# A change to a kernel

A Trainium2 kernel in raw Bass. Each change is traced through the code before it is run; then its result is given, and at the end why.

## The inputs

From the reference program:

~~~python
D_MODEL = 1024
BATCH = 1
SEQ = 512
DEPTH = 2
DEC_BATCH = 1
DEC_SEQ = 256
PAST_LEN = 128
N_META = 16
BLOCK = 128
WINDOW = 128
N_HEADS = 8
N_KV_HEADS = 2
GQA_GROUP = N_HEADS // N_KV_HEADS
HEAD_DIM = 64
Q_DIM = N_HEADS * HEAD_DIM
KV_DIM = N_KV_HEADS * HEAD_DIM
POOL_DIM = D_MODEL // 2
POOL_WINDOWS = (2, 4, 8, 16)
N_POOL_GROUPS = len(POOL_WINDOWS)
POOL_GROUP = POOL_DIM // N_POOL_GROUPS
IN_DIM = Q_DIM + 2 * KV_DIM + POOL_DIM
MIX_DIM = Q_DIM + POOL_DIM
N_FOURIER_GROUPS = 4
FOURIER_GROUP = D_MODEL // N_FOURIER_GROUPS
D_FF = 2816
N_EVEN = (DEPTH + 1) // 2
N_ODD = DEPTH // 2
EPS = 1e-6
NEG_INF = -1e30
kernel_name = "hybrid_bidir_swa_pool_fnet_encoder"
_drawn_inputs = setup_inputs
def setup_inputs(seed: int = 0) -> dict:
    key = jax.random.key(seed)
    ks = jax.random.split(key, 20)
    f32 = jnp.float32
    def nrm(k, shape, scale):
        return jax.random.normal(k, shape, f32) * scale
    def gain(k, shape):
        return 1.0 + 0.02 * jax.random.normal(k, shape, f32)
    return {
        "x_prompt": nrm(ks[0], (BATCH, SEQ, D_MODEL), 1.0),
        "x_sample": nrm(ks[1], (DEC_BATCH, DEC_SEQ, D_MODEL), 1.0),
        "meta_tokens": nrm(ks[2], (N_META, D_MODEL), 1.0),
        "norm_ffn1": gain(ks[3], (DEPTH, D_MODEL)),
        "ffn1_w_gate": nrm(ks[4], (DEPTH, D_MODEL, D_FF), D_MODEL ** -0.5),
        "ffn1_w_up": nrm(ks[5], (DEPTH, D_MODEL, D_FF), D_MODEL ** -0.5),
        "ffn1_w_down": nrm(ks[6], (DEPTH, D_FF, D_MODEL), D_FF ** -0.5),
        "norm_mix": gain(ks[7], (DEPTH, D_MODEL)),
        "w_in_ap": nrm(ks[8], (N_EVEN, D_MODEL, IN_DIM), D_MODEL ** -0.5),
        "attn_sink": nrm(ks[9], (N_EVEN, N_HEADS), 0.5),
        "pool_w": nrm(ks[10], (N_EVEN, N_POOL_GROUPS, POOL_GROUP, POOL_GROUP), POOL_GROUP ** -0.5),
        "pool_scale": gain(ks[11], (N_EVEN, POOL_DIM)),
        "w_out_ap": nrm(ks[12], (N_EVEN, MIX_DIM, D_MODEL), MIX_DIM ** -0.5),
        "w_out_fourier": nrm(ks[13], (N_ODD, D_MODEL, D_MODEL), D_MODEL ** -0.5),
        "norm_ffn2": gain(ks[14], (DEPTH, D_MODEL)),
        "ffn2_w_gate": nrm(ks[15], (DEPTH, D_MODEL, D_FF), D_MODEL ** -0.5),
        "ffn2_w_up": nrm(ks[16], (DEPTH, D_MODEL, D_FF), D_MODEL ** -0.5),
        "ffn2_w_down": nrm(ks[17], (DEPTH, D_FF, D_MODEL), D_FF ** -0.5),
        "norm_final": gain(ks[18], (D_MODEL,)),
    }
def setup_inputs(seed=0):
    import zlib
    import numpy as np
    out = dict(_drawn_inputs(seed))
    spreads = {}
    factors = {'norm_ffn1': 5.222,
     'norm_mix': 3.657,
     'attn_sink': 60.352,
     'pool_scale': 5.024,
     'norm_ffn2': 6.078,
     'norm_final': 8.391}
    for name, (base, spread) in spreads.items():
        noise = np.random.default_rng([zlib.crc32(name.encode()), seed]).standard_normal(out[name].shape)
        drawn = base * np.exp(spread * noise) if base else spread * noise
        out[name] = __import__('jax').numpy.asarray(drawn.astype(out[name].dtype))
    for name, factor in factors.items():
        out[name] = (out[name] * factor).astype(out[name].dtype)
    return out
~~~

## The kernel

This version passes the check below. Parts that the changes do not touch are left out, as marked.

~~~python
from contextlib import ExitStack
from dataclasses import dataclass
import numpy as np
import concourse.bass as bass
from concourse import mybir
from concourse.alu_op_type import AluOpType as ALU
P = 128
D_MODEL, D_FF, N_META = 1024, 2816, 16
L_PROMPT, L_SAMPLE = 512 + N_META, 256 + N_META
SEQS = ((0, L_PROMPT), (L_PROMPT, L_SAMPLE))
T = L_PROMPT + L_SAMPLE
TH = T // 2
KD = D_MODEL // P
KP = KD // 2
# ... lines 15 to 21 left out
POOL_W = T + 4 * PAD
ATT_TILES = [(s0, L, t, min(P, L - t)) for s0, L in SEQS for t in range(0, L, P)]
SCORES = 16
HEAD_ORDER = (0, 4, 1, 5, 2, 6, 3, 7)
ATT_ORDER = [3, 6, 1, 2, 0, 5, 4, 7]
END_ROWS = ATT_TILES[ATT_ORDER[-1]][3]
END_KEYS = P + END_ROWS
@dataclass
class AttUnit:
    at: int
    tile: int
    side: int
# ... lines 34 to 49 stand in the diff
FT = [(106, [0, 106, 212, 318, L_PROMPT - 106]), (92, [0, 92, L_SAMPLE - 92])]
FT_TILES = [(SEQS[s][0] + t, FT[s][0], s) for s in range(2) for t in FT[s][1]]
FOLD = [L // 2 + 2 for _, L in SEQS]
NF = sum(FOLD)
GROUP = 256
DCOL = GROUP + 2
MX = 66
# ... lines 57 to 60 left out
FFN_TOKENS = (
# ... lines 62 to 66 left out
FFN_COLS = [sum(n for _, n in bank_runs[0]) for bank_runs in FFN_TOKENS]
# ... lines 68 to 71 left out
CHUNK_OF = [c for c, n in enumerate(CHUNKS) for _ in range(n)]
# ... lines 73 to 88 left out
QUARTER = KP * P
QUARTER_AT = {"A11": 0, "A21": QUARTER, "A12": 2 * QUARTER, "A22": 3 * QUARTER}
NS = 6
# ... lines 92 to 94 left out
N_IN = 10
# ... lines 96 to 112 left out
END_PARTS = ((0, 512, N_META), (512, 256, S0 + N_META))
END_TILES = [n // P for _, n, _ in END_PARTS]
W_UNITS = []
# ... lines 116 to 118 left out
GU = [[0] * FF_TILES for _ in range(N_FFN)]
DS = [[[0] * GROUPS for _ in range(PLAIN_CHUNK)] for _ in range(N_FFN)]
DN = [[0] * KD for _ in range(N_FFN)]
KEPT = {}
WIN, WOUT, WF = [], [], []
_next, _holds, _uses = 0, [None] * RING, [0] * RING
def plan_load(what, cols):
# ... lines 126 to 135 left out
    LOADS.append(Load(what, cols, place * QUARTER, place, 16 * _uses[place], over))
    return len(LOADS) - 1
def plan_raw(what, cols, kind="raw"):
    load = plan_load(what, cols)
    LAST_UNIT[load] = len(W_UNITS)
    W_UNITS.append(Unit(kind, {kind: load}, 0, cols))
    return len(W_UNITS) - 1
def plan_strassen(what):
    of = {name: plan_load((*what, name), QUARTER) for name in ("A21", "A11", "A22", "A12")}
    first = len(W_UNITS)
    for n, kind in enumerate(WEIGHT_OF):
        if kind[0] == "S":
            SUM_AT[first + n] = len(SUM_AT) + 1
        else:
            LAST_UNIT[of[kind]] = first + n
        W_UNITS.append(Unit(kind, of, 0, QUARTER))
    for name, kind in (("A11", "S3"), ("A21", "S3"), ("A22", "S1"), ("A12", "S4")):
        LAST_SUM[of[name]] = SUM_AT[first + WEIGHT_OF.index(kind)]
    return first
# ... lines 155 to 170 left out
        for part, k in enumerate(parts_of(CMAX)):
# ... lines 172 to 174 left out
def plan_square(name, first_units, blocks):
    for r in range(blocks):
        first_units.append(len(W_UNITS))
        for half in range(2):
            plan_raw((name, 2 * r + half), QUARTER)
plan_ffn(0)
plan_square("w_in", WIN, N_IN)
OUT_BLOCKS = ((0, 1), (1, 1), (0, 0), (1, 0)) + tuple((m, half) for m in range(2, KD) for half in range(2))
for _m, _half in OUT_BLOCKS:
    WOUT.append(len(W_UNITS))
    plan_raw(("w_out", 2 * _m + _half), QUARTER)
def out_unit(m, half):
    return WOUT[OUT_BLOCKS.index((m, half))]
# ... lines 188 to 199 left out
    for _kind, _at, _cols in (("even", 0, 4 * P), ("raw", 8 * P, P), ("odd", 0, 4 * P)):
# ... lines 201 to 212 left out
LOW_AT = {n: sum(1 for o in LOW_BY_DMA[:i + 1] if o % NS == n % NS) for i, n in enumerate(LOW_BY_DMA)}
# ... lines 214 to 219 left out
for _u in range(N_UNITS):
    _n += _u not in LOW_AT
    LO_AT.append(_n)
# ... lines 223 to 228 left out
FORMS_BEFORE = [sum(4 * KP if g in EARLY else KD + len(SUMS) for g in range(f)) for f in range(N_FFN + 1)]
ADDED_BEFORE = [sum(4 * KP if g in EARLY else len(SUMS) for g in range(f)) for f in range(N_FFN + 1)]
GAINED_BEFORE = [sum(KP if g in EARLY else 1 for g in range(f)) for f in range(N_FFN + 1)]
def block_at(f, m):
    return FORMS_BEFORE[f] + TILES[f].index(m) + 1
def sum_form_at(f, name):
    return FORMS_BEFORE[f] + KD + SUMS.index(name) + 1
def pair_form_at(f, k, name):
    return FORMS_BEFORE[f] + 4 * k + PAIR_FORMS[name]
def added_at(f, name):
    return ADDED_BEFORE[f] + ADD_ORDER.index(name) + 1
def pair_added_at(f, k, name):
    return ADDED_BEFORE[f] + 4 * k + SUMS.index(name) + 1
def strassen_before(J):
    f, j = divmod(J, FF_TILES)
    return sum(FF_TILES - LEADS[g] for g in range(f)) + max(0, j - LEADS[f])
def act_at(f, c, k, name):
    return N_ACT * f + len(ACT_FORMS) * (2 * c + k) + ACT_FORMS.index(name) + 1
def plain_act_at(f, t):
    return N_ACT * f + len(ACT_FORMS) * N_PAIRS + t + 1
def act_sum_at(f, c, k, name):
    return len(ACT_SUMS) * (N_PAIRS * f + 2 * c + k) + ACT_SUMS.index(name) + 1
# ... lines 251 to 267 left out
for _f in range(N_FFN):
    for _j in range(FF_TILES):
        _n += 2 if _j + 1 == FF_TILES else 1
        SCALED_AT.append(_n)
def build(nc, x, gains, sinks, ident_in, alibi_in, alibi_end_in, sink_end_in, edges_in, pool_w_in,
# ... lines 273 to 279 left out
    def scope(tensors):
        own = ExitStack()
        out = [own.enter_context(nc.sbuf_tensor(name, shape, dt)) for name, shape, dt in tensors]
        own.close()
        return out
# ... lines 285 to 288 left out
    h = sb("h", [P, KD, T])
# ... lines 290 to 296 left out
    rstd = sb("rstd", [P, T])
    var = sb("var", [P, KD])
    rstd_tok = sb("rstd_tok", [P, KD])
    WL, XF, AC = NS * QUARTER, 7 * KP * TH, 7 * 2 * TH
    (w_lo, xf_hi, xf_lo, act_hi, act_lo, g0, g1, up, p5) = scope([
# ... lines 302 to 304 left out
        ("g0", [P, T], f32), ("g1", [P, T], f32), ("up", [P, T], f32), ("p5", [P, TH], f32)])
    gate = (g0, g1)
    (w_sum, _, xf32, _, act32, square_g, sum_sq_g) = scope([
# ... lines 308 to 310 left out
        ("square_g", [P, T], f32), ("sum_sq_g", [P, T], f32)])
    (_, plain_hi_act, _, plain_lo_act) = scope([
        ("before_ph", [P, WL + 2 * XF], f32), ("plain_hi_act", [P, CMAX, T], f32r),
        ("fill_ph", [P, AC - CMAX * T], f32), ("plain_lo_act", [P, CMAX, T], f32r)])
    (_, plain_act_h32, _, plain_act) = scope([
        ("before_p32", [P, WL + 2 * XF], f32), ("plain_act_h32", [P, CMAX, T], f32),
        ("fill_p32", [P, AC - CMAX * T], f32), ("plain_act", [P, CMAX, T], f32)])
    (_, square_x1, square_x2, _, sum_sq_x, square_x0) = scope([
        ("before_sq", [P, WL + 5 * KP * TH], f32), ("square_x1", [P, T], f32), ("square_x2", [P, T], f32),
        ("fill_sq", [P, XF - 2 * T], f32), ("sum_sq_x", [P, T], f32), ("square_x0", [P, T], f32)])
    squares_x = (square_x0, square_x1, square_x2)
    (_, kept_hi, _, kept_lo) = scope([
        ("w_lo_k", [P, WL], f32),
# ... lines 324 to 327 left out
    projected = 6 * T + 4 * POOL_W
    rest = 2 * XF - 2 * KD * T - projected - len(ATT_TILES) * P - 2 * (4 + END_KEYS) - 8 - 8 * END_ROWS
    (_, xn_hi, xn_lo, q_sb, k_sb, v_sb, u_pad, v_tok, alibi_end, sink_end, q_end, _, mx_hi, mx_lo) = scope([
        ("w_lo_m", [P, WL], f32),
        ("xn_hi", [P, KD, T], f32r), ("xn_lo", [P, KD, T], f32r),
        ("q_sb", [P, 4, T], f32), ("k_sb", [P, T], f32), ("v_sb", [P, T], f32),
        ("u_pad", [P, 4, POOL_W], f32), ("v_tok", [P, len(ATT_TILES), P], f32),
        ("alibi_end", [P, 2, 4 + END_KEYS], f32), ("sink_end", [P, 8], f32),
        ("q_end", [P, 2, 4, END_ROWS], f32), ("fill_m", [P, rest], f32),
        ("mx_hi", [P, KD, T], f32r), ("mx_lo", [P, KD, T], f32r)])
    (_, prob_t, score) = scope([
        ("w_lo_a", [P, WL], f32),
        ("prob_t", [P, 2, 2, 3, 4, P], f32),
        ("score", [P, SCORES, 1 + KEYS], f32)])
    (_, score_first, row_min, row_sum, rden) = scope([
# ... lines 343 to 348 stand in the diff
        ("before_pool", [P, WL + 2 * XF + 4 * T], f32),
        ("pool_a", [P, POOL_W], f32), ("pool_b", [P, POOL_W], f32),
        ("fill_pool", [P, 3 * T - 2 * POOL_W], f32), ("pool_w", [P, 4, P], f32),
        ("fill_alibi", [P, 5 * T - 4 * P], f32), ("alibi", [P, N_HEADS, 1 + KEYS], f32),
        ("edges", [P, 4, 2, 2, PAD], f32)])
    CS = 2 * (5 * FOLD[0] + 3 * FOLD[1])
    DFT = 4 * DCOL
    (_, y_hi, y_lo, yx_hi, yx_lo, _, fx_hi, fx_lo, cs_hi, cs_lo, pd0_hi, pd0_lo, pd1_hi, pd1_lo, pd2_hi, pd2_lo,
     px_hi, px_lo) = scope([
         ("w_lo_f", [P, WL], f32),
         ("y_hi", [P, 2, 8, DCOL], f32r), ("y_lo", [P, 2, 8, DCOL], f32r),
         ("yx_hi", [P, 8, MX], f32r), ("yx_lo", [P, 8, MX], f32r),
         ("fill_f", [P, 2 * XF - 2 * KD * T - 32 * DCOL - 16 * MX], f32),
         ("fx_hi", [P, KD, T], f32r), ("fx_lo", [P, KD, T], f32r),
# ... lines 363 to 367 left out
    (_, pd3_hi, pd3_lo, _, dft_hi, dft_lo) = scope([
        ("before_pd3", [P, WL + XF + 3 * KP * TH], f32),
        ("pd3_hi", [P, 2, NF], f32r), ("pd3_lo", [P, 2, NF], f32r),
        ("fill_dft", [P, XF - 3 * KP * TH - 4 * NF + 2 * AC + 3 * T + TH - DFT], f32),
        ("dft_hi", [P, 2, DCOL], f32r), ("dft_lo", [P, 2, DCOL], f32r)])
    pd_hi_of, pd_lo_of = (pd0_hi, pd1_hi, pd2_hi, pd3_hi), (pd0_lo, pd1_lo, pd2_lo, pd3_lo)
    banks = ctx.enter_context(nc.psum_tensor("banks", [P, 8, 512], f32))
# ... lines 375 to 409 left out
    in_evac = sem("in_evac")
# ... lines 411 to 436 left out
    def norm_of(stage):
        return NORMS.index(stage)
# ... lines 439 to 442 left out
    def sums_before(i):
        return 7 * i - (1 if i > NORMS.index("mix_1") else 0)
    def norm_of_ffn(f):
        return NORMS.index(("ffn1_0", "ffn2_0", "ffn1_1", "ffn2_1")[f])
    def plain_of(i):
        return (xn_hi, xn_lo) if i == NORMS.index("mix_0") else (fx_hi, fx_lo)
# ... lines 449 to 453 left out
        at = LOADS[u.of[u.kind]].at + u.at
        return raw[:, at:at + u.cols]
    def quarter(u, name):
        at = LOADS[u.of[name]].at
        return raw[:, at:at + QUARTER]
    def table(r, cols, rows=P):
        at = LOADS[TABLES[r]].at
# ... lines 461 to 467 left out
    def token_parts(f):
        out = []
        for half, bank_runs in enumerate(FFN_TOKENS[f]):
            c = 0
            for t, n in bank_runs:
                out.append((half, c, t, n))
# ... lines 474 to 487 left out
    def _(sp):
        def load(n):
            x = LOADS[n]
            for before in x.over:
                if before in TABLES:
                    sp.wait_ge(table_done, TABLES.index(before) + 1)
                if LAST_UNIT.get(before) in LOW_AT:
                    sp.wait_ge(w_hi_done, HI_AT[LAST_UNIT[before]])
                elif before in LAST_UNIT:
# ... lines 497 to 501 left out
        for n, m in enumerate(TILES[0]):
            sp.dma_start(h[:, m, :], x[:, m * T:(m + 1) * T]).then_inc(h_in[m], 16)
# ... lines 504 to 519 left out
        for part, (_, n, t) in enumerate(END_PARTS):
            for m in range(KD):
                sp.wait_ge(y_done, part * KD + m + 1)
                sp.dma_start(y[:, m * T + t:m * T + t + n], h[:, m, t:t + n]).then_inc(y_out, 16)
# ... lines 524 to 528 left out
    q_end_done = sem("q_end_done")
    v_tok_done = sem("v_tok_done")
    score_ps = sem("score_ps")
    score_done = sem("score_done")
# ... lines 533 to 535 left out
    prob_t_done = sem("prob_t_done")
    rden_done = sem("rden_done")
    norm_done = sem("norm_done")
    tile_out = sem("tile_out")
    mix_hi_done = sem("mix_hi_done")
    mix_ready = sem("mix_ready")
# ... lines 542 to 562 left out
        if tile < 5:
            return (2 * tile + part) * FOLD[0]
        return 10 * FOLD[0] + (2 * (tile - 5) + part) * FOLD[1]
    def prob_of(x, j):
        part = prob_t[:, x.at % 2, x.side, j]
        if x.full:
            return part[..., x.head, :]
# ... lines 570 to 576 stand in the diff
    @block.gpsimd
    def _(pool):
        nc.gpsimd.memset(ones[:, :], 1.0).then_inc(setup_done, 1)
        nc.gpsimd.memset(minus_half[:, :], -0.5).then_inc(setup_done, 1)
        nc.gpsimd.memset(var[:, :], 1.0).then_inc(setup_done, 1)
        pool.wait_ge(setup_done, 3)
# ... lines 583 to 599 left out
        def network(f, name):
            first = GU[f][0] + 8
            low_parts(GU[f][0], first)
            power(norm_of(name))
            low_parts(first, DN[f][0] + (2 * KD if f == 1 else 0))
        network(0, "ffn1_0")
        pool.wait_ge(unit_done, WIN[0])
# ... lines 607 to 610 left out
        for g, w in enumerate(POOL_WINDOWS):
            pool.wait_ge(pad_done, 3)
            pool.wait_ge(in_evac, g + 1)
# ... lines 614 to 624 left out
            for side, (a, b) in enumerate((POOL_AT, ends)):
                part = src[:, a:b + PAD].rearrange("p c -> p c")
                for s, at in enumerate((a, b)):
                    last = nc.gpsimd.tensor_tensor(src[:, at:at + PAD], src[:, at:at + PAD],
                                                   edges[:, g, s, side, :], ALU.mult)
                    if not (side and s):
# ... lines 631 to 639 left out
        pool.wait_ge(score_done, sum(x.full for x in UNITS))
        pool.dma_start(mx_lo[:, KP:KD, :], u_low[:, :, 0:T]).then_inc(low_moved, 16)
# ... lines 642 to 660 left out
        for kind, g in CD_ORDER:
            if kind == "cd":
                cd += 1
                pool.wait_ge(cd_done, 8 * cd)
                for (dst, src) in ((yx_hi, y_hi), (yx_lo, y_lo)):
                    for s, (rows, _) in enumerate(FT):
                        c = slice(0, 5) if s == 0 else slice(5, 8)
# ... lines 668 to 676 left out
        for part, n in enumerate(END_TILES):
            pool.wait_ge(end_var, part + 1)
            c = slice(4 * part, 4 * part + n)
            nc.gpsimd.tensor_tensor(rstd_tok[:, c], var[:, c], minus_half[:, c], ALU.pow).then_inc(end_rstd, 1)
    @block.scalar
    def _(act):
        A = nc.scalar
        made = [0]
        def weight_hi(n):
# ... lines 686 to 689 left out
            elif u.kind[0] == "S":
# ... lines 691 to 700 left out
        def weights_to(k, limit=N_UNITS):
            while made[0] < N_UNITS and HI_ORDER[made[0]] < limit and due(HI_ORDER[made[0]]) <= k + HI_AHEAD:
                weight_hi(HI_ORDER[made[0]])
                made[0] += 1
# ... lines 705 to 743 left out
        def form_high(f, name):
# ... lines 745 to 749 left out
            if name == "N4":
                act.wait_ge(unit_done, GU[f][1] + LEAD_OF[1].index("A21") + 1)
# ... lines 752 to 848 left out
        def ffn(f, norm_after):
# ... lines 850 to 936 left out
            elif f == 2:
# ... lines 938 to 947 left out
        def exp_pair(q, first):
            rows = UNITS[4 * q].rows
            k0, k1 = keys_of(UNITS[4 * q].tile)
            for c in (first, first + 1):
                u = 4 * q + c
                act.wait_ge(score_done, u + 1)
                A.activation(score_of(u, 0, 1 + k1 - k0), score_of(u, 0, 1 + k1 - k0), ACT.Exp,
                             bias=row_min[0:rows, q % 2, c:c + 1], scale=-1.0,
                             accum_out=row_sum[0:rows, q % 2, c:c + 1]).then_inc(prob_done, 1)
        def prob_copy(u):
            x = UNITS[u]
            k0, k1 = keys_of(x.tile)
            act.wait_ge(prob_t_ps, u + 1)
            if x.at >= 2 and UNITS[u - 1].at < x.at:
                act.wait_ge(tile_out, x.at - 1)
            n = -(-(k1 - k0) // P)
            A.activation(prob_of(x, slice(0, n)),
                         banks[:, 4 + u % 2, 0:n * P].rearrange("p (j r) -> p j r", r=P)[:, :, 0:x.rows],
                         ACT.Copy).then_inc(prob_t_done, 1)
        def out_hi(at):
            s0, L, t, rows = ATT_TILES[ATT_ORDER[at]]
            act.wait_ge(tile_out, at + 1)
            A.activation(mx_hi[:, 0:4, s0 + t:s0 + t + rows],
                         banks[:, 6 + at % 2, 0:4 * rows].rearrange("p (k r) -> p k r", k=4),
                         ACT.Copy).then_inc(mix_hi_done, 1)
        def values_out():
            at7 = banks[:, 7, :].rearrange("p (i c) -> p i c", i=4)
            act.wait_ge(v_tok_ps, 1)
            A.activation(v_tok[:, 0:4, :], banks[:, 6, :].rearrange("p (i c) -> p i c", i=4), ACT.Copy)\
                .then_inc(v_tok_done, 1)
            act.wait_ge(v_tok_ps, 2)
            A.activation(v_tok[:, 5:7, :], at7[:, 1:3, :], ACT.Copy).then_inc(v_tok_done, 1)
            A.activation(v_tok[0:END_ROWS, 4:8:3, :], at7[0:END_ROWS, 0:4:3, :], ACT.Copy).then_inc(v_tok_done, 1)
# ... lines 981 to 985 left out
        for r in range(N_IN):
            weights_to(WIN[r])
            weights_to(WIN[r] + 1)
            if r in (6, 7):
                pooled_hi(2 * (r - 6))
                pooled_hi(2 * (r - 6) + 1)
            elif r == 8:
# ... lines 993 to 1012 stand in the diff
            weights_to(WOUT[2 * m] + 1)
            if m == KD - 1:
                weights_to(GU[1][0])
            act.wait_ge(out_added, m + 1)
            if m < KD - 1:
                norm_tile(norm_of("ffn2_0"), m)
# ... lines 1019 to 1022 left out
        for kind, g in CD_ORDER:
# ... lines 1024 to 1033 left out
            elif kind == "pd":
# ... lines 1035 to 1051 left out
    def _(dve):
        V = nc.vector
        summed, made = [0], [0]
        def weight_sum(n):
# ... lines 1056 to 1062 left out
            elif u.kind == "S2":
                dve.wait_ge(sum_made, SUM_AT[n - 1])
                ins = V.tensor_tensor(out, w_sum[:, (n - 1) % NS, :], quarter(u, "A11"), ALU.subtract)
            elif u.kind == "S4":
# ... lines 1067 to 1076 left out
        def weights_to(k, limit=N_UNITS):
            while made[0] <= min(k + LO_AHEAD, limit - 1):
                while summed[0] <= min(made[0] - LO_AHEAD + SUM_AHEAD, limit - 1):
                    if W_UNITS[summed[0]].kind[0] == "S":
                        weight_sum(summed[0])
                    summed[0] += 1
                if made[0] not in LOW_AT:
                    weight_lo(made[0])
                made[0] += 1
# ... lines 1086 to 1102 left out
        def plain_lo(i, m):
            dve.wait_ge(xn_hi_done, PLAIN.index(i) * KD + m + 1)
# ... lines 1105 to 1115 left out
        def t1_sum(f):
            first = FFN_TOKENS[f][0][0][0]
            for half, c, t, n in token_parts(f):
                if half:
                    last = V.tensor_tensor(xf32[:, FORM_AT["T1"], :, c:c + n], h[:, 0:KD:2, t:t + n],
                                           h[:, 0:KD:2, first + c:first + c + n], ALU.subtract)
# ... lines 1122 to 1167 left out
        def pair_low(f, m):
# ... lines 1169 to 1177 left out
            if odd:
                dve.wait_ge(t1_gained, GAINED_BEFORE[f] + k + 1)
                dve.wait_ge(form_ready, pair_form_at(f, k, "T1"))
                V.scalar_tensor_tensor(t2, h[:, m, TH:T], g, t2, ALU.mult, ALU.subtract).then_inc(form_added, 1)
# ... lines 1182 to 1196 left out
            else:
                V.tensor_tensor(t2, h[:, m, TH:T], h[:, m, 0:TH], ALU.subtract).then_inc(form_added, 1)
# ... lines 1199 to 1248 left out
        def ffn(f, norm_before, norm_after):
# ... lines 1250 to 1328 left out
            def plain_gate(j, J):
                base, n = plain_bank(j), GU[f][j]
                kinds = LEAD_OF[j]
                dve.wait_ge(unit_done, n + kinds.index("A12") + 1)
                V.tensor_tensor(two(gate[j % 2][:, 0:W]), banks[:, base:base + 2, 0:C], two(rstd[:, 0:W]),
                                ALU.mult).then_inc(scaled, 1)
                dve.wait_ge(unit_done, n + kinds.index("A22") + 1)
# ... lines 1336 to 1383 left out
            def end_diagonal(part):
                dve.wait_ge(end_rstd, part + 1)
                c, n, _ = END_PARTS[part]
# ... lines 1387 to 1391 left out
            def end_scale(part, m):
                i = norm_of("final")
                dve.wait_ge(end_bcast, part + 1)
                _, n, t = END_PARTS[part]
# ... lines 1396 to 1420 left out
            for c, n_tiles in enumerate(CHUNKS):
                for j in range(max(LEADS[f], CHUNK_AT[c]), CHUNK_AT[c] + n_tiles):
# ... lines 1423 to 1432 left out
                    elif after_down:
                        down_adds(c - 1, GROUPS - 1, len(PRODUCTS) - 1)
                    elif j:
# ... lines 1436 to 1496 left out
                    if t == 0 and c:
                        for part in range(GROUPS):
                            for q in range(len(PRODUCTS)):
                                if q:
                                    down_adds(c - 1, part, q - 1)
                                elif part:
# ... lines 1503 to 1506 left out
                                elif part == 0 and q == 2:
                                    up_first(j, J)
                                elif part == 0 and q == 4:
                                    scale_gate(j, S + 1)
                                elif part == 1 and q == 1:
# ... lines 1512 to 1541 left out
            if f == 0:
                variance(norm_after)
        dve.wait_ge(gain_in, 16)
        for n, m in enumerate(TILES[0]):
            norm_tile(0, m)
            if n in (1, 5):
                weights_to(n // 4 - 3)
# ... lines 1549 to 1564 stand in the diff
                    dve.wait_ge(prob_t_ps, u - SCORES + 1)
                if x.full:
                    bias = alibi[0:rows, 4 * UNITS[u].side + UNITS[u].head]
                else:
                    bias = alibi_end[0:rows, UNITS[u].side]
                V.tensor_tensor_reduce(out=score_of(u, 0, 1 + k1 - k0),
                                       in0=banks[0:rows, u % 4, 0:1 + k1 - k0],
                                       in1=bias[:, off:off + 1 + k1 - k0], scale=1.0,
                                       scalar=bias[:, 0:1], op0=ALU.add, op1=ALU.min,
                                       accum_out=row_min[0:rows, q % 2, c:c + 1])\
                    .then_inc(score_done, 1)
        def norm_quad(q):
            rows = UNITS[4 * q].rows
            k0, k1 = keys_of(UNITS[4 * q].tile)
            dve.wait_ge(prob_done, 4 * q + 4)
            V.reciprocal(rden[0:rows, q % 2, :], row_sum[0:rows, q % 2, :]).then_inc(rden_done, 1)
            dve.wait_ge(rden_done, q + 1)
            for c in range(4):
                at = score_of(4 * q + c, 1, 1 + k1 - k0)
                V.tensor_scalar(at, at, rden[0:rows, q % 2, c:c + 1], None, ALU.mult)\
                    .then_inc(norm_done, 1)
        def tile_lo(at):
            s0, L, t, rows = ATT_TILES[ATT_ORDER[at]]
            dve.wait_ge(mix_hi_done, at + 1)
            V.tensor_tensor(mx_lo[:, 0:4, s0 + t:s0 + t + rows],
                            banks[:, 6 + at % 2, 0:4 * rows].rearrange("p (k r) -> p k r", k=4),
                            as32(mx_hi[:, 0:4, s0 + t:s0 + t + rows]),
                            ALU.subtract).then_inc(mix_ready, 1)
        def sinks_in():
# ... lines 1594 to 1596 left out
            V.tensor_scalar(alibi_end[0:4 * END_ROWS, :, 0], sink_end[0:4 * END_ROWS, 0:2], -1.0, None, ALU.mult)\
                .then_inc(sink_set, 1)
            dve.wait_ge(sink_set, 2)
        def pooled_lo(g):
            dve.wait_ge(pool_hi, g + 1)
            sc = gain[:, len(NORMS) * KD + g:len(NORMS) * KD + g + 1]
            V.scalar_tensor_tensor(two(u_low[:, g, 0:T]), slot(2 + g % 2), sc, two(as32(mx_hi[:, KP + g, :])),
                                   ALU.mult, ALU.subtract).then_inc(pool_ready, 1)
# ... lines 1605 to 1610 stand in the diff
                                ALU.mult)
                V.tensor_tensor(u_pad[:, r, PAD + TH:PAD + L_PROMPT], banks[:, 2 * s + 1, 0:cut],
                                rstd[:, TH:L_PROMPT], ALU.mult)
                V.tensor_tensor(u_pad[:, r, POOL_AT[1]:POOL_AT[1] + L_SAMPLE],
                                banks[:, 2 * s + 1, cut:TH], rstd[:, L_PROMPT:T],
                                ALU.mult).then_inc(in_evac, 1)
            elif r < 6:
                dst = v_sb if r == 4 else k_sb
                V.tensor_tensor(two(dst[:, :]), slot(s), two(rstd[:, :]), ALU.mult)\
                    .then_inc(in_evac, 1)
# ... lines 1621 to 1648 stand in the diff
                weights_to(GU[1][0])
                add_square(norm_of("ffn2_0"), KD - 2)
            dve.wait_ge(unit_done, out_done(m))
            V.tensor_tensor(two(h[:, m, :]), banks[:, out_bank(m):out_bank(m) + 2, 0:TH], two(h[:, m, :]), ALU.add)\
                .then_inc(out_added, 1)
            if m < KD - 1:
# ... lines 1655 to 1661 left out
        for kind, g in CD_ORDER:
# ... lines 1663 to 1672 left out
            elif kind == "pd":
# ... lines 1674 to 1685 left out
        for m in range(KD):
# ... lines 1687 to 1689 left out
            for s0, L in SEQS:
                half = L // 2 + 1
                fwd, bwd = h[:, m, s0:s0 + half], h[:, m, s0 + half:s0 + L]
                V.tensor_tensor(fwd, even[:, c0:c0 + half], fwd, ALU.add).then_inc(even_added, 1)
                V.tensor_tensor(bwd, even[:, c0 + half - 2:c0:-1], bwd, ALU.add).then_inc(even_added, 1)
                c0 += L // 2 + 2
# ... lines 1696 to 1701 left out
            for s0, L in SEQS:
                half = L // 2 + 1
                fwd, bwd = h[:, m, s0:s0 + half], h[:, m, s0 + half:s0 + L]
                V.tensor_tensor(fwd, odd[:, c0:c0 + half], fwd, ALU.add)
                last = V.tensor_tensor(bwd, bwd, odd[:, c0 + half - 2:c0:-1], ALU.subtract)
                c0 += L // 2 + 2
# ... lines 1708 to 1713 left out
    def _(pe):
        M = nc.tensor
        def triple(out, lhs, rhs, first, last):
            (a_hi, a_lo), (b_hi, b_lo) = lhs, rhs
            for j, (a, b) in enumerate(((a_hi, b_hi), (a_hi, b_lo), (a_lo, b_hi))):
                ins = M.matmul(out, a, b, start=first and j == 0, stop=last and j == 2)
            return ins
        def token_halves(bank, lhs, rhs_hi, rhs_lo, cols, first, last):
            for j, (a, b) in enumerate(((lhs[0], rhs_hi), (lhs[0], rhs_lo), (lhs[1], rhs_hi))):
                for half in range(2):
                    ins = M.matmul(banks[:, bank + half, 0:cols], a,
                                   b[:, half * cols:(half + 1) * cols],
                                   start=first and j == 0, stop=last and j == 2)
            return ins
        def weights(n, k, rows=P):
            cols = slice(k * P, (k + 1) * P)
# ... lines 1730 to 1736 left out
        def square_block(n, bank, x_hi, x_lo, before=None):
            for kt in range(KD):
                if kt % KP == 0:
                    weights_ready(n + kt // KP)
                if before:
                    before(kt)
                ins = token_halves(bank, weights(n + kt // KP, kt % KP), x_hi[:, kt, :], x_lo[:, kt, :],
                                   TH, kt == 0, kt == KD - 1)
                if kt % KP == KP - 1:
                    ins.then_inc(unit_done, 1)
        def statistics(i):
            pe.wait_ge(sum_done, sums_before(i) + 7)
            pe.wait_ge(setup_done, 3)
            for k in range(KD):
                ins = M.matmul(banks[0:100, STAT, k:k + 1], sums_of(i, 0)[1][:, 100 * k:100 * k + 100], ones[:, 0:1],
                               start=True, stop=True)
            ins.then_inc(stat_done, 1)
        def odd_statistics(part):
# ... lines 1755 to 1761 left out
            for k, (t0, rows, _) in enumerate(FT_TILES):
                ins = M.matmul(banks[0:rows, STAT, k:k + 1], source[:, t0:t0 + rows], ones[:, 0:1],
                               start=part == 0 and k == 0, stop=part == 1, skip_group_check=True)
            if part:
                ins.then_inc(stat_done, 1)
        def broadcast(i):
            pe.wait_ge(diag_done, BCAST_NORMS.index(i) + 1)
            halves = FFN_TOKENS[NORM_FFN.get(NORMS[i], 1)]
            for half, bank_runs in enumerate(halves):
                c = 0
                for t, n in bank_runs:
                    ins = M.matmul(banks[:, AUX + half, c:c + n], ones[0:100, :],
# ... lines 1774 to 1776 left out
        def ffn(f, norm_before):
            C = FFN_COLS[f]
            def product(j, q):
# ... lines 1780 to 1782 left out
                if q == 0 and j > 1 and j - 1 in CHUNK_AT:
                    pe.wait_ge(strassen_added, added_down(down_at(f, CHUNK_OF[j], 0) - 1, PRODUCTS.index("P2"), 1))
# ... lines 1785 to 1842 left out
            def end_broadcast(part):
                pe.wait_ge(end_diag, part + 1)
                c, n, _ = END_PARTS[part]
                M.matmul(banks[:, 2 + part, 0:n], ones[:, :], diag[:, c:c + n], start=True, stop=True)\
                    .then_inc(end_bcast, 1)
            def down_group(c, g):
# ... lines 1849 to 1851 left out
                for q, name in enumerate(PRODUCTS):
                    weights_ready(n0 + q)
                    form, fresh = FORM_OF[q], name in ("P1", "P5", "P2")
                    for mu in range(2):
                        if name == "P1" and d:
                            pe.wait_ge(strassen_added, added_down(d - 1, -1, 1))
                        elif name == "P5" and g == 0:
                            pe.wait_ge(g2_done, S)
                            pe.wait_ge(g1_done, S)
                        elif name == "P5":
                            pe.wait_ge(strassen_added, added_down(d - 1, PRODUCTS.index("P3"), 1))
                        elif name == "P2" and g == 0:
                            pe.wait_ge(up1_done, J)
                        elif name == "P2":
                            pe.wait_ge(strassen_added, added_down(d - 1, PRODUCTS.index("P2"), 1))
                        elif not fresh:
                            read = {"P6": "P1", "P3": "P5", "P7": "P6", "P4": "P7"}[name]
                            pe.wait_ge(strassen_added, added_down(d, PRODUCTS.index(read), mu))
                        out = banks[:, down_bank(d, DOWN_ADDS[q][0], mu), 0:C]
                        for k in range(2):
# ... lines 1872 to 1877 left out
                            M.matmul(out, a_hi, b_hi, start=fresh and k == 0, stop=False, skip_group_check=True)
                            M.matmul(out, a_hi, b_lo, start=False, stop=False, skip_group_check=True)
                            ins = M.matmul(out, a_lo, b_hi, start=False, stop=k == 1, skip_group_check=True)
                        ins.then_inc(unit_done if mu else down_part, 1)
            def ending(c):
                D = f * KD
                for step in range(2 * KD):
# ... lines 1885 to 1889 left out
                    c0, cols, _ = END_PARTS[part]
                    t, cols = 0, slice(c0, c0 + cols)
# ... lines 1892 to 1913 left out
            if f not in EARLY:
# ... lines 1915 to 1917 left out
                for u in range(4):
                    if u == 2:
                        pe.wait_ge(rstd_done, BCAST_NORMS.index(i) + 1)
# ... lines 1921 to 1955 left out
        for n in range(WARM_UP):
            M.matmul(banks[:, 7, 0:P], ones[:, :], ones[:, :], start=True, stop=True)
        ffn(0, norm_of("ffn1_0"))
        square_block(WIN[0], 0, xn_hi, xn_lo, lambda kt: pe.wait_ge(xn_ready, kt + 1))
        statistics(norm_of("mix_0"))
        square_block(WIN[1], 2, xn_hi, xn_lo, lambda kt: broadcast(norm_of("mix_0")) if kt == 4 else None)
        def scores(u):
            x = UNITS[u]
            s0, L, t, rows = ATT_TILES[x.tile]
            k0, k1 = keys_of(x.tile)
            part = slice(64 * x.side, 64 * x.side + 64)
            if x.full:
                q = q_sb[part, x.head, s0 + t:s0 + t + rows]
            else:
                pe.wait_ge(q_end_done, 2)
                q = q_end[part, x.at - (len(ATT_TILES) - 2)].rearrange("p h r -> p (h r)")
            M.matmul(banks[0:x.rows, u % 4, 1:1 + k1 - k0], q,
                     k_sb[part, s0 + k0:s0 + k1], start=True, stop=True).then_inc(score_ps, 1)
        def transposes(u):
            x = UNITS[u]
            rows = x.rows
            k0, k1 = keys_of(x.tile)
            pe.wait_ge(norm_done, u + 1)
            if u >= 2:
                pe.wait_ge(prob_t_done, u - 1)
            for j in range((k1 - k0 + P - 1) // P):
                kr = min(P, k1 - k0 - j * P)
                ins = M.transpose(banks[0:kr, 4 + u % 2, j * P:j * P + rows],
# ... lines 1984 to 2008 stand in the diff
            if g >= 2:
                pe.wait_ge(pool_ready, g - 1)
            M.matmul(banks[:, b, 0:TH], pool_w[:, g, :], u_pad[:, g, PAD:PAD + TH], start=True, stop=True)
            M.matmul(banks[:, b + 1, 0:cut], pool_w[:, g, :], u_pad[:, g, PAD + TH:PAD + L_PROMPT],
                     start=True, stop=True)
            M.matmul(banks[:, b + 1, cut:TH], pool_w[:, g, :],
                     u_pad[:, g, POOL_AT[1]:POOL_AT[1] + L_SAMPLE], start=True, stop=True).then_inc(pool_ps, 1)
        def values_by_token():
            pe.wait_ge(pool_ready, 4)
            for i, (s0, L, t, rows) in enumerate(ATT_TILES):
                ins = M.transpose(banks[0:rows, 6 + i // 4, i % 4 * P:i % 4 * P + P], v_sb[:, s0 + t:s0 + t + rows],
                                  ident[:, :])
                if i % 4 == 3:
                    ins.then_inc(v_tok_ps, 1)
        def among_in(r, kt):
            if (r, kt) == (8, 3):
                pe.wait_ge(in_evac, 8)
                for b in range(4):
                    M.matmul(banks[:, b, 0:1], ident[:, :], u_pad[:, 0, POOL_W - PAD:POOL_W - PAD + 1],
# ... lines 2028 to 2039 stand in the diff
            pe.wait_ge(in_evac, r - 1)
            if r == 8:
                pe.wait_ge(pool_ready, 3)
            elif r == 9:
                pe.wait_ge(v_tok_done, 3)
            square_block(WIN[r], in_bank(r), xn_hi, xn_lo, lambda kt, r=r: among_in(r, kt))
# ... lines 2046 to 2049 left out
            elif r == 6:
                pooled(2)
                pooled(3)
            elif r == 7:
                values_by_token()
        def out_half(m, half, first, last):
            n = out_unit(m, half)
            weights_ready(n)
            if half and m == 2:
                pe.wait_ge(low_moved, 16)
            for k in range(KP):
                kt = KP * half + k
                x_lo = u_low[:, k, 0:T] if half and m < 2 else mx_lo[:, kt, :]
# ... lines 2063 to 2093 stand in the diff
            out_half(m, 0, False, True)
        for m in range(2, KD):
            if m >= 4:
                pe.wait_ge(out_added, m - 1)
            out_half(m, 0, True, False)
            out_half(m, 1, False, True)
        ffn(1, norm_of("ffn2_0"))
# ... lines 2101 to 2103 left out
        for kind, g in CD_ORDER:
            if kind == "cd":
                for i, (t0, rows, s) in enumerate(FT_TILES):
                    if cd >= len(FIRST_CD):
                        pe.wait_ge(cd_done, cd - 3)
                    elif cd_bank(cd) >= 4:
                        pe.wait_ge(down_added, 3 * KD - (1 if cd_bank(cd) < 6 else 0))
                    for kt in range(2):
                        if i == 0:
                            pe.wait_ge(xn_ready, KD + 2 * g + kt + 1)
                        x_pair = (fx_hi[:, 2 * g + kt, t0:t0 + rows], fx_lo[:, 2 * g + kt, t0:t0 + rows])
                        ins = triple(banks[0:rows, cd_bank(cd), 0:DCOL], x_pair,
                                     (dft_hi[:, kt, :], dft_lo[:, kt, :]), kt == 0, kt == 1)
# ... lines 2117 to 2183 left out
def alibi_end_table():
    r = np.tile(np.arange(END_ROWS), 4)[:, None, None]
    j = np.arange(END_KEYS)[None, None, :] - P
    dist = np.abs(j - r)
    slopes = np.repeat(alibi_slopes().reshape(2, 4), END_ROWS, axis=1).T[:, :, None]
    out = np.zeros((P, 2, 4 + END_KEYS), np.float32)
    out[0:4 * END_ROWS, :, 1:1 + END_KEYS] = np.where(dist <= WINDOW, slopes * dist, -NEG_INF)
    return out.reshape(P, 2 * (4 + END_KEYS))
def edge_table():
    out = np.ones((4, 2, 2, PAD))
    for g, w in enumerate(POOL_WINDOWS):
        for s, (_, L) in enumerate(SEQS):
            t = np.arange(L)
            count = np.clip(t + w - w // 2, 0, L) - np.clip(t - w // 2, 0, L)
            out[g, s, 0], out[g, s, 1] = w / count[:PAD], w / count[-PAD:]
    return np.ascontiguousarray(np.broadcast_to(out.astype(np.float32).reshape(1, -1), (P, 4 * 4 * PAD)))
def dft_tables():
# ... lines 2201 to 2209 left out
    for s, (rows, starts) in enumerate(FT):
        L = SEQS[s][1]
        norm = 1.0 / np.sqrt(GROUP * L)
        done = 0
        for t0 in starts:
            t = t0 + np.arange(rows)[:, None]
            angle = 2 * np.pi * ((t * np.arange(FOLD[s])[None, :]) % L) / L
            own = t >= done
            done = t0 + rows
            for f in (np.cos(angle), np.sin(angle)):
# ... lines 2220 to 2223 left out
                cols.append(full)
# ... lines 2225 to 2228 left out
def kernel(**inputs):
# ... lines 2230 to 2241 left out
    sink_end[0:4 * END_ROWS] = np.tile(np.repeat(a["attn_sink"][0].reshape(2, 4), END_ROWS, axis=1).T, (1, 2))
# ... lines 2243 to 2246 left out
    def pairs(blocks):
        n, _, cols = blocks.shape
# ... lines 2249 to 2283 left out
    for name, value in arrays.items():
        value = np.ascontiguousarray(value)
        launched[name + "_dram"] = value
        args.append(nc.dram_tensor(name + "_dram", value.shape, mybir.dt.from_np(value.dtype),
                                   kind="ExternalInput").ap())
    args.append(nc.dram_tensor("y_dram", (P, KD * T), mybir.dt.float32, kind="ExternalOutput").ap())
# ... lines 2290 to 2294 left out
~~~

## The check

Each version is built for the chip and then run in the instruction-level simulator with its race detector on. The run must end, and the outputs must be finite and agree with the reference within bounds. A version can fail by a data race, a semaphore race, a deadlock, NaN or inf, wrong values, a read of memory that it has not written, or a refusal by the build. The simulator fills memory that was never written with NaN and refuses most reads of bytes that still belong to an earlier tile. The race detector takes semaphore waits and drains, with what follows from them, as order. Queue order serves between TensorE's matmuls and transposes, except in the row-tile case below; on another engine it does not order a compute instruction's write after an earlier compute instruction's read, whatever the distance. It also counts as data races, when nothing orders them, two engines on one PSUM bank and 32-partition quadrant, reads included; two matmuls from different row tiles of one tiling mode into one bank and quadrant; and two Pool instructions in which different Q7 cores both read or both write the same 16 partitions, the cores being counted from each operand's start partition. A wait on an engine's compute instruction covers its earlier compute instructions. Most reads of SBUF or PSUM bytes last written under another tensor's name are refused, padding included.

## Change 1, to the kernel above

~~~diff
--- before.py
+++ after.py
@@ -34,16 +34,13 @@
     head: int
     rows: int
     full: bool
-UNITS = []
-LAST_OF = []
-for _at, _i in enumerate(ATT_ORDER):
-    if ATT_TILES[_i][3] == P:
-        for _hd in HEAD_ORDER:
-            UNITS.append(AttUnit(_at, _i, _hd // 4, _hd % 4, P, True))
-    else:
-        for _side in range(2):
-            UNITS.append(AttUnit(_at, _i, _side, 0, 4 * END_ROWS, False))
-    LAST_OF.append(len(UNITS) - 1)
+FULL_TILES = sum(1 for i in ATT_ORDER if ATT_TILES[i][3] == P)
+QUADS = [(0, 0), (1, 0), (0, 1), (1, 1)] + [(at, half) for at in range(2, FULL_TILES) for half in range(2)]
+UNITS = [AttUnit(at, ATT_ORDER[at], hd // 4, hd % 4, P, True)
+         for at, half in QUADS for hd in HEAD_ORDER[4 * half:4 * half + 4]]
+UNITS += [AttUnit(at, i, side, 0, 4 * END_ROWS, False)
+          for at, i in enumerate(ATT_ORDER) if ATT_TILES[i][3] < P for side in range(2)]
+LAST_OF = [max(u for u, x in enumerate(UNITS) if x.at == at) for at in range(len(ATT_TILES))]
 NU = len(UNITS)
 NQ = NU // 4
 KEYS = 3 * P
@@ -343,6 +340,8 @@
         ("before_first", [P, WL + 2 * XF + 2 * KD * T + PAD], f32),
         ("score_first", [P, 4, 280], f32), ("row_min", [P, 2, 4], f32), ("row_sum", [P, 2, 4], f32),
         ("rden", [P, 2, 4], f32)])
+    (_, score_next) = scope([
+        ("before_next", [P, WL + 2 * KD * T + 5 * T], f32), ("score_next", [P, 2, 280], f32)])
     (_, u_low) = scope([
         ("before_low", [P, WL + 2 * KD * T + 6 * T], f32), ("u_low", [P, 4, POOL_W], f32r)])
     (_, pool_a, pool_b, _, pool_w, _, alibi, edges) = scope([
@@ -570,7 +569,11 @@
         return part.rearrange("p j h r -> p j (h r)" if isinstance(j, slice) else "p h r -> p (h r)")[..., 0:x.rows]
     FULL_OFF = [u for u, x in enumerate(UNITS) if x.full and ATT_TILES[x.tile][2] == 0]
     def score_of(u, a, b):
-        return score_first[0:UNITS[u].rows, u, a:b] if u < 4 else score[0:UNITS[u].rows, u % SCORES, a:b]
+        if u < 4:
+            return score_first[:, u, a:b]
+        if u < 6:
+            return score_next[:, u - 4, a:b]
+        return score[0:UNITS[u].rows, u % SCORES, a:b]
     def keys_of(i):
         s0, L, t, rows = ATT_TILES[i]
         return max(0, t - P), min(L, t + 2 * P)
@@ -993,20 +996,20 @@
                 values_out()
                 exp_pair(0, 0)
                 exp_pair(0, 2)
+            elif r == 9:
+                exp_pair(1, 0)
         weights_to(WOUT[0])
         act.wait_ge(unit_done, WIN[N_IN - 1] + 2)
-        for u in range(4):
-            prob_copy(u)
+        OUT_HI = {6: 0, 7: 1, 9: 2, 11: 3, 13: 4}
         for q in range(1, NQ + 1):
             for first in (0, 2):
-                if q < NQ:
+                if q < NQ and (q, first) != (1, 0):
                     exp_pair(q, first)
-                if q >= 2:
-                    prob_copy(4 * (q - 1) + first)
-                    prob_copy(4 * (q - 1) + first + 1)
-            if q >= 4 and q % 2 == 0:
-                out_hi((q - 4) // 2)
-        for at in range((NQ - 2) // 2, len(ATT_TILES)):
+                prob_copy(4 * (q - 1) + first)
+                prob_copy(4 * (q - 1) + first + 1)
+                if first == 0 and q in OUT_HI:
+                    out_hi(OUT_HI[q])
+        for at in range(len(OUT_HI), len(ATT_TILES)):
             out_hi(at)
         for m in range(KD):
             weights_to(WOUT[2 * m])
@@ -1549,16 +1552,16 @@
         ffn(0, norm_of("ffn1_0"), norm_of("mix_0"))
         diagonal(norm_of("mix_0"))
         spread(norm_of("mix_0"))
-        def score_quad(q):
+        def score_pair(q, first):
             x = UNITS[4 * q]
             rows = x.rows
             k0, k1 = keys_of(x.tile)
             off = k0 - (ATT_TILES[x.tile][2] - P)
-            if 4 * q == FULL_OFF[0]:
+            if 4 * q + first == FULL_OFF[0]:
                 dve.wait_ge(score_done, 4 * q)
                 V.tensor_copy(alibi[:, :, P:P + 1], alibi[:, :, 0:1]).then_inc(sink_set, 1)
                 dve.wait_ge(sink_set, 3)
-            for c in range(4):
+            for c in (first, first + 1):
                 u = 4 * q + c
                 dve.wait_ge(score_ps, u + 1)
                 if u >= SCORES:
@@ -1605,6 +1608,8 @@
         for r in range(N_IN):
             s = in_bank(r) // 2
             dve.wait_ge(unit_done, WIN[r] + 2)
+            if r == N_IN - 1:
+                score_pair(1, 2)
             if r < 4:
                 cut = L_PROMPT - TH
                 V.tensor_tensor(u_pad[:, r, PAD:PAD + TH], banks[:, 2 * s, 0:TH], rstd[:, 0:TH],
@@ -1621,28 +1626,35 @@
             else:
                 V.scalar_tensor_tensor(two(q_sb[:, r - 6, :]), slot(s), -HEAD_DIM ** -0.5,
                                        two(rstd[:, :]), ALU.mult, ALU.mult).then_inc(in_evac, 1)
-            weights_to(WIN[r] + 2)
-            weights_to(WIN[r] + 3)
+            if r < N_IN - 1:
+                weights_to(WIN[r] + 2)
+                weights_to(WIN[r] + 3)
             if r in (5, 6):
                 pooled_lo(2 * (r - 5))
                 pooled_lo(2 * (r - 5) + 1)
             elif r == 7:
                 sinks_in()
-                score_quad(0)
+                score_pair(0, 0)
+                score_pair(0, 2)
             elif r == 8:
                 norm_quad(0)
-        dve.wait_ge(in_evac, N_IN)
-        for n, i in enumerate(ATT_ORDER[-2:]):
-            s0, L, t, rows = ATT_TILES[i]
-            V.tensor_copy(q_end[:, n, :, :], q_sb[:, :, s0 + t:s0 + t + rows]).then_inc(q_end_done, 1)
-        for q in range(1, NQ):
-            score_quad(q)
-            if q >= 2:
-                norm_quad(q - 1)
-            if q >= 5 and q % 2 == 1:
-                tile_lo((q - 5) // 2)
+                score_pair(1, 0)
+        TILE_LO = {7: 0, 8: 1, 10: 2, 12: 3}
+        for q in range(2, NQ):
+            score_pair(q, 0)
+            score_pair(q, 2)
+            norm_quad(q - 1)
+            if q == 2:
+                weights_to(WIN[N_IN - 1] + 3)
+            if q == 4:
+                dve.wait_ge(in_evac, N_IN)
+                for n, i in enumerate(ATT_ORDER[-2:]):
+                    s0, L, t, rows = ATT_TILES[i]
+                    V.tensor_copy(q_end[:, n, :, :], q_sb[:, :, s0 + t:s0 + t + rows]).then_inc(q_end_done, 1)
+            if q in TILE_LO:
+                tile_lo(TILE_LO[q])
         norm_quad(NQ - 1)
-        for at in range((NQ - 4) // 2, len(ATT_TILES)):
+        for at in range(len(TILE_LO), len(ATT_TILES)):
             tile_lo(at)
         for m in range(KD):
             if m == KD - 1:
@@ -1984,25 +1996,29 @@
                                   score_of(u, 1 + j * P, 1 + j * P + kr),
                                   ident[0:rows, 0:rows])
             ins.then_inc(prob_t_ps, 1)
-        def times_v(at):
+        def value_parts(at):
+            k0, k1 = keys_of(ATT_ORDER[at])
+            return (k1 - k0 + P - 1) // P
+        def times_v(at, j):
             i = ATT_ORDER[at]
             s0, L, t, rows = ATT_TILES[i]
             k0, k1 = keys_of(i)
-            pe.wait_ge(prob_t_done, LAST_OF[at] + 1)
-            if at == 0:
-                pe.wait_ge(in_evac, N_IN)
-            if at >= 2:
-                pe.wait_ge(mix_ready, at - 1)
-            n = (k1 - k0 + P - 1) // P
+            if j == 0:
+                pe.wait_ge(prob_t_done, LAST_OF[at] + 1)
+                if at == 0:
+                    pe.wait_ge(in_evac, N_IN)
+                if at >= 2:
+                    pe.wait_ge(mix_ready, at - 1)
+            n = value_parts(at)
             tile0 = i - t // P + k0 // P
-            for j in range(n):
-                kr = min(P, k1 - k0 - j * P)
-                for side in range(2):
-                    part = slice(64 * side, 64 * side + 64)
-                    p = prob_t[0:kr, at % 2, side, j].rearrange("p h r -> p (h r)")
-                    ins = M.matmul(banks[part, 6 + at % 2, 0:4 * rows], v_tok[0:kr, tile0 + j, part],
-                                   p[:, 0:4 * rows], start=j == 0, stop=j == n - 1)
-            ins.then_inc(tile_out, 1)
+            kr = min(P, k1 - k0 - j * P)
+            for side in range(2):
+                part = slice(64 * side, 64 * side + 64)
+                p = prob_t[0:kr, at % 2, side, j].rearrange("p h r -> p (h r)")
+                ins = M.matmul(banks[part, 6 + at % 2, 0:4 * rows], v_tok[0:kr, tile0 + j, part],
+                               p[:, 0:4 * rows], start=j == 0, stop=j == n - 1, skip_group_check=True)
+            if j == n - 1:
+                ins.then_inc(tile_out, 1)
         def pooled(g):
             cut, b = L_PROMPT - TH, 4 + 2 * (g % 2)
             pe.wait_ge(pooled_done, g + 1)
@@ -2028,12 +2044,12 @@
                              start=True, stop=True)
                 for u in range(4):
                     scores(u)
-            elif (r, kt) == (9, 4):
+            elif (r, kt) == (9, 2):
+                pe.wait_ge(score_done, 4)
+                for u in range(4, 8):
+                    scores(u)
+            elif (r, kt) == (9, 7):
                 pe.wait_ge(in_evac, 9)
-                pe.wait_ge(score_done, 2)
-                scores(4)
-                scores(5)
-            elif (r, kt) == (9, 7):
                 transposes(0)
                 transposes(1)
         for r in range(2, N_IN):
@@ -2063,31 +2079,33 @@
                 ins = token_halves(out_bank(m), weights(n, k), mx_hi[:, kt, :], x_lo, TH,
                                    first and k == 0, last and k == KP - 1)
             ins.then_inc(unit_done, 1)
-        transposes(2)
-        transposes(3)
-        pe.wait_ge(in_evac, N_IN)
-        pe.wait_ge(score_done, 4)
-        scores(6)
-        scores(7)
         AHEAD = 8
         for u in range(AHEAD, NU + AHEAD, 2):
             if u < NU:
                 pe.wait_ge(score_done, u - 2)
+                if u == 10:
+                    pe.wait_ge(in_evac, N_IN)
                 scores(u)
                 scores(u + 1)
             v = u - AHEAD
+            if v == 0:
+                transposes(2)
+                transposes(3)
             if v == NU - 4:
                 pe.wait_ge(score_done, NU - 2)
                 out_half(0, 1, True, False)
             if v >= 4:
                 transposes(v)
                 transposes(v + 1)
-            if v - 3 in LAST_OF:
-                times_v(LAST_OF.index(v - 3))
+            for at in range(FULL_TILES):
+                j = (v - LAST_OF[at] - 3) // 2
+                if 0 <= j < value_parts(at):
+                    times_v(at, j)
         pe.wait_ge(score_done, NU)
         out_half(1, 1, True, False)
-        for at in range(len(ATT_TILES) - 2, len(ATT_TILES)):
-            times_v(at)
+        for at in range(FULL_TILES - 1, len(ATT_TILES)):
+            for j in range(1 if at < FULL_TILES else 0, value_parts(at)):
+                times_v(at, j)
         pe.wait_ge(prob_t_done, NU)
         pe.wait_ge(mix_ready, len(ATT_TILES))
         for m in range(2):
~~~

### Trace

1. Hunks in order.
- UNITS, QUADS, LAST_OF: the order of attention units is rebuilt, and the tiles at=0 and at=1 are interleaved.
- Scope `score_next` is added: [P,2,280] at WL+2·KD·T+5T.
- `score_of`: u<4 goes to `score_first`, u 4..5 to `score_next`, the rest to `score`.
- ACT: `exp_pair(1, 0)` moves to r==9, `prob_copy(0..3)` enters the loop, and `out_hi` is placed by OUT_HI.
- DVE: `score_quad` becomes `score_pair`; `score_pair(1, 2)` precedes the r=9 evacuation; `weights_to(WIN[9]+3)` and q_end move to q==2 and q==4; `tile_lo` is placed by TILE_LO.
- PE: `times_v(at, j)` does one part per call, in banks 6 and 7. Scores 4..7 are issued at (9,2) into banks 0..3. The waits on `in_evac` are moved. The main loop spreads the parts of `times_v` over v.

2. Units by hand. ATT_TILES has prompt t=0,128,256,384,512 as tiles 0..4 and sample t=0,128,256 as 5..7; tiles 4 and 7 have 16 rows. With ATT_ORDER [3,6,1,2,0,5,4,7], FULL_TILES is 6. QUADS has 4+8=12 entries, so 48 full units, then 4 end units: NU=52, NQ=13. Units 0..3 are at=0, 4..7 are at=1, 8..11 are at=0, 12..15 are at=1, and 16..23 are at=2. LAST_OF = 11, 15, 23, 31, 39, 47, 49, 51. Every full quad holds one tile, which `UNITS[4 * q]` needs. The full units are the first 48, so the Pool wait on 48 scores still covers all alibi reads.

3. Does `score_next` land on live bytes? Relative to WL, q_sb starts at 12800, k_sb at 16000, v_sb at 16800 and u_pad at 17600. `score_next` covers 16800..17360, inside v_sb. The last reader of v_sb is `values_by_token`, issued by PE after block 7. DVE writes `score_next` only after `dve.wait_ge(score_ps, u + 1)` with u=4, and PE issues those scores at (9,2), later in its order. That wait covers the transposes. Tiles 3 and 6 have 272 keys, so 273 columns fit in 280, and every column read was written under the same name.

4. Are units 6 and 7 in `score` safe against xn? Their slots lie at about 8454..9224, inside xn_lo, which block 9 still reads. `score_pair(1, 2)` follows `dve.wait_ge(unit_done, WIN[r] + 2)` at r=9, so those reads are complete.

5. Scores 4..7 at (9,2): they use q_sb heads 0 and 1, evacuated at r=6 and r=7, and (8,3) has already waited for `in_evac` 8. Banks 0..3 are free by `score_done` 4. Units 8 and 9 need head 2, covered by `in_evac` 9 at (9,7); units 10 and 11 need head 3, covered by the new `if u == 10` wait. At u=8 the wait on `score_done` 6 frees banks 0 and 1. Column 0 of the four banks was written at (8,3).

6. Statistics slots: `score_pair(q)` rewrites `row_min[q % 2]` after `norm_quad(q-2)`, which waited on `prob_done` 4q-4. ACT rewrites `row_sum` after `score_done` 4q+1, later on DVE than `norm_quad(q-2)`. The rewrite of `rden` is ordered through `prob_done` in the same way.

7. The `prob_t` slots, `at % 2`. The lines of `prob_copy` are unchanged: `if x.at >= 2 and UNITS[u - 1].at < x.at: act.wait_ge(tile_out, x.at - 1)`. For u=16, x.at=2 and UNITS[15].at=1, so ACT waits for `tile_out` >= 1. As a guard against overwriting slot 0 this is right: tile at=0 must be multiplied first. When does PE post that increment?

8. `times_v` posts `tile_out` only at `if j == n - 1`. For at=0 the tile is 3, keys 256..528, 272 of them, so `value_parts(0)` = 399//128 = 3 and the last j is 2. The loop computes `j = (v - LAST_OF[at] - 3) // 2`: v=14 gives 0, v=16 gives 1, v=18 gives 2. So the first `tile_out` comes at v=18.

9. Within trip v=18 (u=26), PE runs `scores(26)`, `scores(27)`, then `transposes(18)`, `transposes(19)`, and only then `times_v(0, 2)`. `transposes(u)` has `pe.wait_ge(prob_t_done, u - 1)`: for u=18 that is 17. Is 17 reachable without `tile_out`? `prob_t_done` rises by one per `prob_copy`, so the copies of units 0..15 give 16. The seventeenth is `prob_copy(16)`, which first waits for `tile_out` >= 1. No other printed line increments either semaphore.

10. Could another order break this? ACT issues `prob_copy(16)` at q=5, first=0, after `exp_pair(5, 0)`. Its wait blocks the ACT queue. PE holds matmuls in program order, so `times_v(0, 2)` cannot pass the wait before `transposes(18)`. The cycle is closed: PE needs copy 16, copy 16 needs `tile_out` 1, and `tile_out` 1 lies behind PE's wait. It does not depend on timing.

11. Is the cycle reached? At v=14 `times_v(0, 0)` needs `prob_t_done` 12, which ACT gives at q=3, first=2, with its transposes issued at v=10. At v=16 `transposes(17)` needs 16, which is copy 15 and available at q=4. At v=18 the scores need `score_done` 24; DVE's q=5 scores need `prob_t_ps` up to 8 only. Progress reaches the cycle.

12. Other tiles: at=1 finishes at v=22, and unit 24's copy waits on `tile_out` 2, while `transposes(23)` needs only 22. For at=2, v=30 against unit 32, `transposes(31)` needs 30. Only at=0 is late, since its units end at 11 while the next user of the slot starts at 16. After the loop, at=5 gets j=1 and both end tiles get parts 0 and 1, so the counts are complete.

13. The moved `weights_to` on DVE: the ring and look-ahead lines are left out, so a second stall cannot be settled, and none is needed. The split accumulations stay in their own banks 6 and 7 between parts, with `start` only at j=0.

14. Weighing: score memory, banks and statistics close. The certain fault is the three-way circle at v=18 between `transposes(18)`, `prob_copy(16)` and `times_v(0, 2)`, met on every schedule. The run is expected to stop there.

Verdict before the run: it deadlocks (chance of passing: 3 in 100).

### Result

The version deadlocked.

~~~text
DeadlockException: Deadlock detected!
simulate(): machine quiescent with 28 timeline(s) still parked — deadlock:
  core 0 I-10101: parked on SemWait { wait: SyncWait { sync_type: semaphore, id: 181, ant_name: Some("prob_done"), wait_mode: sem_ge_imm, wait_value: Some(24), wait_reg: None }, receive_overhead_ns: 7 }
  core 0 I-1889: parked on SemWait { wait: SyncWait { sync_type: semaphore, id: 179, ant_name: Some("score_done"), wait_mode: sem_ge_imm, wait_value: Some(48), wait_reg: None }, receive_overhead_ns: 8 }
  core 0 I-20183: parked on SemWait { wait: SyncWait { sync_type: semaphore, id: 183, ant_name: Some("prob_t_done"), wait_mode: sem_ge_imm, wait_value: Some(17), wait_reg: None }, receive_overhead_ns: 29 }
[cut]
~~~

## Trying a fix

Steps 8 to 10 found this fault: PE's `prob_t_done` 17 is `transposes(18)`, DVE's `prob_done` 24 is `norm_quad(5)`, and Pool's `score_done` 48 waits behind them. `tile_out` 1 must precede `transposes(18)`; moving the loop over tiles supplies that without altering any part's trip.

~~~diff
--- before.py
+++ after.py
@@ -2095,11 +2095,11 @@
                 pe.wait_ge(score_done, NU - 2)
                 out_half(0, 1, True, False)
-            if v >= 4:
-                transposes(v)
-                transposes(v + 1)
             for at in range(FULL_TILES):
                 j = (v - LAST_OF[at] - 3) // 2
                 if 0 <= j < value_parts(at):
                     times_v(at, j)
+            if v >= 4:
+                transposes(v)
+                transposes(v + 1)
         pe.wait_ge(score_done, NU)
         out_half(1, 1, True, False)
~~~

At v=18 `times_v(0, 2)` needs only copies 0 to 11, so `tile_out` 1 now precedes `transposes(18)`. Later tiles finish at v=22, 30, 38 and 44, before copies 24, 32, 40 and 48 hold up PE. At v=50 `times_v(5, 0)` needs copy 47 and `mix_ready` 4, both reachable. Banks 6 and 7 still alternate. The remaining risk is a race or wrong value in the later trips, which the deadlock may have hidden. Chance of passing: 86 in 100.

The patched version passed the check.

The run confirms that the deadlock is gone, with no second fault behind it in the simulator; the patched version was not run on a chip. The patch cures the fault and gives up no line of the change. Its cost is order: in a trip with both, `transposes` now queue behind the waits of `times_v`. By the printed waits, starting tile at=0's parts one trip earlier, at v=12, would also post `tile_out` in time; this was not run.

## Why change 1 failed

The rule: on an in-order queue, an increment that another engine needs must not stand behind a wait that can be satisfied only after it. It applies here through program order on PE and the slot guard in `prob_copy`.

Before the change tile at=0 ended at unit 7 and ran all its parts at v=10, long before unit 16 needed the slot. A chip would hang too: the Trainium skill's page on debugging hangs names unsatisfiable semaphore waits as a cause.

The trace in hindsight. The verdict was right, and steps 7 to 10 decided it: the slot guard, `tile_out` only at v=18, the wait in `transposes(18)`, and `prob_copy(16)` as the sole source of the next increment.

Step 12 holds as well: only at=0 is late. The patched version leaves every part in its trip and changes only the order within a trip, which is enough for at=0.

The score memory and statistics cleared in steps 3 to 6 are unchanged in the patched version. Step 13 left the look-ahead open because its lines are left out; the patched version keeps the moved `weights_to` and runs to the end, so that move causes no stall there.

To carry over. When work is split over later trips or units are interleaved, find the trip that posts the slot's release and compare it with the first trip in which the same queue waits for the slot's next user. Where both fall in one trip, the issue order within it decides.
